# A change to a kernel

A Trainium2 kernel in raw Bass. Each change is traced through the code before it is run; then its result is given, and at the end why.

## The inputs

From the reference program:

~~~python
D_MODEL = 1024
BATCH = 1
SEQ = 256
DEPTH = 1
RET_WIDTH = D_MODEL
RET_HEADS = 8
RET_HEAD_DIM = RET_WIDTH // RET_HEADS
RET_CHUNK = 128
ROPE_BASE = 10000.0
LRU_WIDTH = D_MODEL
LRU_BLOCKS = 8
LRU_BLOCK_DIM = LRU_WIDTH // LRU_BLOCKS
LRU_C = 8.0
CONV_WIDTH = 4
MIX_WIDTH = RET_WIDTH + LRU_WIDTH
IN_SPLITS = (RET_WIDTH, 2 * RET_WIDTH, 3 * RET_WIDTH, 4 * RET_WIDTH, 4 * RET_WIDTH + LRU_WIDTH)
IN_WIDTH = 4 * RET_WIDTH + 2 * LRU_WIDTH
NORM_EPS = 1e-6
DEPTH_2 = 2
CTX_LEN = 256
GRID_W = 64
N_BRANCH = 3
BRANCH_W = D_MODEL // 2
HEAD_DIM = 64
ML_HEADS = 4
ML_HEAD_DIM = BRANCH_W // ML_HEADS
ML_CHUNK = 64
GQA_HEADS = BRANCH_W // HEAD_DIM
GQA_KV_HEADS = 2
GQA_GROUP = GQA_HEADS // GQA_KV_HEADS
NA_HEADS = BRANCH_W // HEAD_DIM
NA_WIN_R = 8
NA_WIN_C = 16
Q_BLOCK = 128
ROPE_THETA = 10000.0
FFN_DIM = ((8 * D_MODEL // 3 + 127) // 128) * 128
CONV_K = 3
EPS = 1e-6
IN_SPLITS_2 = tuple(sum(IN_SIZES[:i + 1]) for i in range(len(IN_SIZES) - 1))
def setup_inputs(seed=0):
    out = dict(first_inputs(seed))
    for name, value in second_inputs(seed + 1).items():
        if name != "x":
            out[name + "_2"] = value
    return out
def setup_inputs(seed=0):
    import zlib
    import numpy as np
    out = dict(_drawn_inputs(seed))
    spreads = {}
    factors = {'conv_b': 2.829,
     'gate_a_b': 34.225,
     'gate_x_b': 23.445,
     'g_post_ffn_2': 2.762,
     'g_ml_out_2': 3.097,
     'g_q_2': 8.0,
     'g_k_2': 8.0,
     'na_rpb_2': 25.557,
     'conv_b_2': 5.458}
    for name, (base, spread) in spreads.items():
        noise = np.random.default_rng([zlib.crc32(name.encode()), seed]).standard_normal(out[name].shape)
        drawn = base * np.exp(spread * noise) if base else spread * noise
        out[name] = jnp.asarray(drawn.astype(out[name].dtype))
    for name, factor in factors.items():
        out[name] = (out[name] * factor).astype(out[name].dtype)
    return out
~~~

## The kernel

This version passes the check below. Parts that the changes do not touch are left out, as marked.

~~~python
from contextlib import ExitStack
import numpy as np
import concourse.bass as bass
from concourse import mybir
F32 = mybir.dt.float32
F32R = mybir.dt.float32r
ACT = mybir.ActivationFunctionType
ALU = mybir.AluOpType
AX = mybir.AxisListType
P = 128
D = 1024
KD = D // P
T = 256
NT = T // P
TT = 2 * T
COLS = 512
# ... lines 17 to 22 stand in the diff
FIRST_MODS, APART = 16, 6
EARLY_MODS = FIRST_MODS + APART
BOTH_MODS = 2 * KD
EPS = 1e-6
HEADS = 8
MH = 4
AH = 8
HD = 64
BW = 512
FF = 2816
FB = FF // P
# ... lines 34 to 69 left out
def chunk(name, l, first, end, tiles=KD):
    return [(name, l, c, k) for c in range(first, end) for k in range(0, tiles, KP)]
def stream():
    out = chunk("w_in", 0, 0, 12)
    for first, end in ((KD, 2 * KD), (0, KD // 2), (KD // 2, KD)):
# ... lines 75 to 93 left out
LAST_OUT = stream().index(("w_out", 0, 0, KD // 2))
# ... lines 95 to 98 left out
    at = [5, 6, 7, 9, 12, 15, 18, 21, 24, 27, 30, 34, 37, 40, 42, 44]
# ... lines 100 to 119 left out
    before = (EARLY_MODS - slot + EARLY_SLOTS - 1) // EARLY_SLOTS
    return slot, before + n // MOD_SLOTS + 1, j - MOD_SLOTS if n >= MOD_SLOTS else slot + EARLY_SLOTS * (before - 1)
def build(nc, wst, mods_in, c_in, x_in, ctx_in, vec_in, tab_in, rot_in, decay_in, gatew_in, rowg_in, gout_in, bias_in, out, plan,
# ... lines 123 to 126 left out
    def sb(name, shape, at, dt=F32):
# ... lines 128 to 134 left out
    R = 96 * KB
# ... lines 136 to 140 left out
    xc = sb("xc", [P, HEADS, T], 40 * KB)
    mix_hi = sb("mix_hi", [P, 2 * KD, T], R, F32R)
    mix_lo = sb("mix_lo", [P, 2 * KD, T], R + 16 * KB, F32R)
    lru_r = sb("lru_r", [P, HEADS, T], R)
# ... lines 145 to 192 left out
    at = [C]
# ... lines 194 to 210 left out
    rs = small("rs", [P, 64])
# ... lines 212 to 224 left out
    lam = sb("lam", [P, 4, HEADS], rows_at)
# ... lines 226 to 311 left out
    raw_loaded = [es.enter_context(nc.semaphore(f"raw_loaded{s}")) for s in range(RING)]
# ... lines 313 to 320 left out
    decay_loaded = es.enter_context(nc.semaphore("decay_loaded"))
# ... lines 322 to 339 left out
        def at(self, key):
            assert planning or (self.name, key) in plan, (self.name, key)
            name, n = plan.get((self.name, key), (self.name, 1))
            return by_name[name], n
# ... lines 344 to 374 left out
    lru_a = Counter("lru_a")
    lru_clamped = Counter("lru_clamped")
    lru_e2 = Counter("lru_e2")
    lru_gated = Counter("lru_gated")
    lru_hi = Counter("lru_hi")
    lru_ix = Counter("lru_ix")
# ... lines 381 to 439 left out
    def take(pe, key, pool="rot"):
# ... lines 441 to 447 left out
    def filled(key):
# ... lines 449 to 461 left out
        last = l == LAYERS - 1
        return int(last), lambda c: slice(T * (c % 2), T * (c % 2) + T) if last else slice(0, TT)
    class Beside:
        def __init__(self, steps, every=1, skip=0):
            self.steps, self.every, self.n = steps, every, -skip
        def slot(self):
            self.n += 1
            if self.n > 0 and int(self.n / self.every) > int((self.n - 1) / self.every):
                next(self.steps, None)
        def finish(self):
            for _ in self.steps:
                pass
# ... lines 474 to 479 left out
        def tell(self, counter, key):
            inc = counter.next(key)
            self.at = counter.name, counter.n
            return inc
# ... lines 484 to 487 left out
        def last(self):
            return by_name[self.at[0]], self.at[1]
        def mark(self, counter, key):
            plan[(counter.name, key)] = self.at
    A, W = Steps("act_chain"), Steps("dve_chain")
    with nc.Block() as block:
        @block.sync
        def _(sp):
# ... lines 496 to 521 left out
            for p in range(NPIECES):
                s = p % RING
                if p >= RING:
                    sp.wait_ge(lo_ready, p - RING + 1)
# ... lines 526 to 537 left out
                if p == 4 * RING - 1:
                    sp.dma_start(decay[:], decay_in).then_inc(decay_loaded, 16)
# ... lines 540 to 547 left out
        def _(pe):
            def gemm(banks, tiles, x_hi, x_lo, weights_stationary, beside=None, inputs=None,
# ... lines 550 to 557 left out
                for some, of in order:
                    for p in some:
# ... lines 560 to 566 left out
                        for key, subs in of:
# ... lines 568 to 582 left out
                            elif p == n - 1 and closes:
                                mm.then_inc(*filled(key))
# ... lines 585 to 608 left out
            for g in range(KD // 2):
# ... lines 610 to 615 left out
                mm.then_inc(*filled(("xT", g)))
            xs = slice(0, T)
            def gate(n):
# ... lines 619 to 623 left out
                mm.then_inc(*filled(("gate", n)))
# ... lines 625 to 628 left out
            def ret_scores(h):
# ... lines 630 to 634 left out
                mm.then_inc(*filled(("rs", h)))
            def ret_out(h):
                pe.wait_ge(*drained_at(("rs", h)))
# ... lines 638 to 642 left out
                mm.then_inc(*filled(("ro", h)))
            def ret_turn(h):
# ... lines 645 to 648 left out
                mm.then_inc(*filled(("ry", h)))
            def norm_T(l, which, gi, pool="rot"):
# ... lines 651 to 654 left out
                for p in range(KD // 2):
# ... lines 656 to 668 left out
                    mm.then_inc(*filled(("nT", l, which, gi, p)))
                if gi and which == "ffn" and l != LAYERS - 1:
                    turn["rot"] -= KD // 2
            def gemm_by_groups(banks, l, which):
                at = pieces[0]
                n = KD // KP
                late = l == 0 and which == "mix"
                held, last_key = {}, banks[-1][0]
                for gi, of in enumerate(groups(l, which)):
                    a, b = of[0] * P, (of[-1] + 1) * P
                    for p in range(n):
# ... lines 680 to 686 left out
                        for key, pool_, subs, stationary in banks:
                            mine = [(oc, wc, xc) for oc, wc, xc in subs if xc.start < b and xc.stop > a]
                            if not mine:
                                continue
                            for oc, wc, xc in mine:
                                x0, x1 = max(a, xc.start), min(b, xc.stop)
                                o = slice(oc.start + x0 - xc.start, oc.start + x1 - xc.start) if stationary else oc
                                for kk in range(KP):
                                    k = p * KP + kk
                                    for t, (w, x) in enumerate(((w_hi, hT_hi), (w_hi, hT_lo), (w_lo, hT_hi))):
# ... lines 697 to 699 left out
                                        wa, xa = w[:, (at + p) % RING, kk, wc], tokens(x, k, slice(x0, x1))
                                        st, mv_ = (wa, xa) if stationary else (xa, wa)
                                        mm = pe.matmul(held[key][:, o], st, mv_, start=opens,
                                                       stop=(k == KD - 1 and t == 2), skip_group_check=True)
                            done = p == n - 1 and all(xc.stop <= b for _, _, xc in subs)
                            if gi == 1 and key == last_key:
                                mm.then_inc(piece_used, 1)
                                if done:
                                    plan[("filled", key)] = ("piece", 0, at + n, at + n)
                            elif done:
                                mm.then_inc(*filled(key))
                                if gi == 0:
                                    b_, count = plan[("filled", key)][1:3]
                                    plan[("filled", key)] = ("bank", b_, count, at + 1)
            def retention_early():
                for s in range(6):
                    if s < 4:
                        ret_scores(s)
                    if 1 <= s <= 4:
                        pe.wait_ge(*drained_at((("in", 4), 1)))
                        ret_out(s - 1)
                    if s >= 2:
                        ret_turn(s - 2)
                    yield
# ... lines 724 to 743 left out
            def out_last():
                at = pieces[0]
                for t in range(NT):
                    for c in range(2):
                        key = (("out", c), t)
                        for p in range(2):
                            n = at + 2 * c + p
                            pieces[0] = max(pieces[0], n + 1)
                            if t == 0:
                                pe.wait_ge(hi_ready, n + 1)
                                pe.wait_ge(lo_ready, n + 1)
                                pe.wait_ge(*drained_at(("ry", 5 + KP * p)))
                            for kk in range(KP):
                                k = 4 + KP * p + kk
                                for i, (w, x) in enumerate(((w_hi, mix_hi), (w_hi, mix_lo), (w_lo, mix_hi))):
                                    mm = pe.matmul(psum(key)[:], x[:, k, t * P:(t + 1) * P], w[:, n % RING, kk, :],
                                                   start=False, stop=(k == KD - 1 and i == 2), skip_group_check=True)
                            if t == NT - 1:
                                mm.then_inc(piece_used, 1)
                        if t == NT - 1:
                            plan[("filled", key)] = ("piece", 0, at + 2 * (c + 1), at + 2 * (c + 1))
                        else:
# ... lines 766 to 772 stand in the diff
            gemm_T(("in", 2), xs, xT_hi, xT_lo)
            first_gates, last_gates = Beside(gates(0, 4), GATE_EVERY), Beside(gates(4, HEADS), GATE_EVERY)
            gemm_T(("in", 3), xs, xT_hi, xT_lo, beside=first_gates)
            first_gates.finish()
            gemm_tok(("in", 4), [0, 1], xT_hi, xT_lo, beside=last_gates)
            last_gates.finish()
            gemm_tok(("in", 5), [0, 1], xT_hi, xT_lo, beside=early)
            for c in (6, 7, 8, 9):
                gemm_T(("in", c), xs, xT_hi, xT_lo, beside=early)
            early.finish()
            for c in (10, 11):
                gemm_tok(("in", c), [0, 1], xT_hi, xT_lo, beside=late)
            for c in range(2):
                gemm_tok(("out", c), [0, 1], mix_hi, mix_lo, beside=late, first_k=KD, closes=False,
                         inputs=None if c else lambda p: lru_y.at(KP * p + KP - 1))
            late.finish()
            for c in range(2):
                if c == 1:
                    norm_T(0, "mix", 0, "ret")
                gemm_tok(("out", c), [0, 1], mix_hi, mix_lo, tiles=4, opens=False, closes=False,
                         inputs=None if c else lambda p: drained_at(("ry", KP * p + KP - 1)))
            out_last()
            for l in range(LAYERS):
# ... lines 796 to 803 left out
                def turn_heads(pool):
                    for t in q_tts:
                        pe.wait_ge(*aq_ready.at((l, t)))
                    for j in range(4):
# ... lines 808 to 810 left out
                        mm.then_inc(*filled(("gqT", l, j)))
# ... lines 812 to 814 left out
                    for j in range(2):
# ... lines 816 to 818 left out
                        mm.then_inc(*filled(("gkT", l, j)))
                        yield
                def attention(kind, v_, prob):
# ... lines 822 to 826 left out
                    def a_scores(h, t):
                        n, cols = keys(t), slice(t * P, (t + 1) * P)
                        ps = [take(pe, (kind, "s", l, h + j, t), "score") for j in range(2)]
                        for i, (q_lo, k_lo) in enumerate(((0, 0), (0, 1), (1, 0))):
                            for j in range(2):
                                mm = pe.matmul(ps[j][:, 0:n], q_of(kind, q_lo, h + j, cols), k_of(kind, k_lo, h + j, n),
                                               start=(i == 0), stop=(i == 2), skip_group_check=True)
                                if i == 2:
                                    mm.then_inc(*filled((kind, "s", l, h + j, t)))
                    def a_turn(h, t):
# ... lines 837 to 840 left out
                        mm.then_inc(*filled((kind, "t", l, h, t)))
                    def a_out(h, t):
# ... lines 843 to 853 left out
                        if h == AH - 2:
                            mm.then_inc(*filled((kind, "o", l, t)))
# ... lines 856 to 867 left out
                gemm_by_groups(first, l, "mix")
                gemm_tok(("aq", l), q_tts, hT_hi, hT_lo)
                pe.wait_ge(*gates_ready.at(l))
                for j in range(2):
# ... lines 872 to 874 left out
                    mm.then_inc(*filled(("gates", l, j)))
# ... lines 876 to 895 left out
                mm.then_inc(*filled(("acol", l)))
                pe.wait_ge(*drained_at((("mv", l), 3)))
                pe.wait_ge(*drained_at(("acol", l)))
                def ml_rows(h):
                    for d in range(2):
# ... lines 901 to 903 left out
                        mm.then_inc(*filled(("mb", l, h, d)))
                def ml_scores(h, s):
# ... lines 906 to 908 left out
                    mm.then_inc(*filled(("ms", l, h, s)))
                def ml_out(h, d):
                    pe.wait_ge(*ml_w_ready.at((l, h)))
                    for g in range(len(q_tts) // 2):
# ... lines 913 to 919 left out
                        mm.then_inc(*filled(("mh", l, h, d, g)))
# ... lines 921 to 951 left out
                def turn_mlstm():
                    pe.wait_ge(*ml_y.at(l))
                    for h in range(MH):
# ... lines 955 to 957 left out
                        mm.then_inc(*filled(("my", l, h)))
# ... lines 959 to 969 left out
                def turn_up():
                    for t in q_tts:
                        pe.wait_ge(*drained_at((("upt", l), t)))
                    for g in range(2):
# ... lines 974 to 978 left out
                        mm.then_inc(*filled((("up", l, 0), g)))
# ... lines 980 to 995 left out
        def _(act):
            a = nc.scalar
            def split_hi(upto):
                while hi_done[0] < min(upto, NPIECES):
                    p = hi_done[0]
                    act.wait_ge(raw_loaded[p % RING], 16 * (p // RING + 1))
                    if p >= RING:
                        act.wait_ge(piece_used, p - RING + 1)
                    used = slice(0, USED_COLS[p])
                    a.activation(w_hi[:, p % RING, :, used], w_raw[:, p % RING, :].rearrange("p (k n) -> p k n", k=KP)[:, :, used],
                                 ACT.Copy).then_inc(hi_ready, 1)
                    hi_done[0] += 1
            def ahead(key):
                split_hi(plan.get(("filled", key), (0, 0, 0, 0))[3] + RING - 1)
            act.dma_start(resid[1][:, 0, :], x_in[:, 0, :]).then_inc(x_loaded[0], 16)
            act.wait_ge(*eps_ready.at(0))
            a.activation(rs[:, 60:61], eps[:], ACT.Sqrt).then_inc(*A.next())
            act.wait_ge(x_loaded[0], 16)
            a.activation(xn1[:, 0, :], resid[1][:, 0, :], ACT.Square, accum_out=ss[:, 0:1]).then_inc(*A.next())
            act.wait_ge(*A.last())
            act.wait_ge(*square_ready.at(0))
            a.activation(rs[:, 0:2], ss[:, 0:2], ACT.Sqrt, scale=1.0 / D, bias=eps[:]).then_inc(*A.tell(root_ready, "b1"))
            act.wait_ge(vec_loaded, 16)
            for g in range(KD // 2):
                split_hi(g + 1)
                act.wait_ge(*filled_at(("xT", g)))
                ps = psum(("xT", g))
                for j in range(2):
                    k = 2 * g + j
                    a.activation(xT_hi[:, k, :], ps[:, j * T:(j + 1) * T], ACT.Copy, scale=V("norm_in_g", k))\
                        .then_inc(*(A.tell(xT_hi_ready, g) if j else A.next()))
            a.activation(lam[:, 0, :], V("lambda", 0, HEADS), ACT.Abs).then_inc(*A.next())
            act.wait_ge(*A.last())
            a.activation(lam[:, 1, :], lam[:, 0, :], ACT.Exp, scale=-1.0).then_inc(*A.next())
            act.wait_ge(*A.last())
            a.activation(lam[:, 2, :], lam[:, 1, :], ACT.Ln, bias=1.0).then_inc(*A.tell(lam_ready, 0))
            split_hi(RING + 1)
            act.wait_ge(c_loaded, 16)
            a.activation(c_rows[:], c_rows[:], ACT.Silu).then_inc(*A.tell(c_ready, 0))
            def lru_in(c):
                for g in range(2):
# ... lines 1037 to 1039 left out
                    for j in range(2):
                        n = 4 * c + 2 * g + j
                        a.activation(xc[:, n, :], psum(key)[:, j * T:(j + 1) * T], ACT.Identity, scale=V("conv_w", 24 + n),
                                     bias=V("conv_b", n)).then_inc(*(A.tell(taps_begun, n // 2) if j else A.next()))
            def lru_gate(n):
                key = ("gate", n)
                ahead(key)
                act.wait_ge(*filled_at(key))
                a.activation(lru_r[:, n, :], psum(key)[:, 0:T], ACT.Sigmoid, bias=V("gate_a_b", n)).then_inc(*A.next())
# ... lines 1049 to 1058 left out
            def silu_T(c):
                for g in range(2):
                    key = (("in", c), g)
                    ahead(key)
                    act.wait_ge(*filled_at(key))
                    b = 4 * (c - 6) + 2 * g
                    a.activation(glT[:, b:b + 2, :], psum(key)[:].rearrange("p (b t) -> p b t", b=2), ACT.Silu)\
                        .then_inc(*A.drain(key))
# ... lines 1067 to 1073 left out
            def ret_sqrt(h, split=True):
                if split:
                    ahead(("ro", h))
                act.wait_ge(*ret_var.at(h))
                a.activation(bnst[:, h % 2, 6:8], bnst[:, 2 + h % 2, 0:2], ACT.Sqrt).then_inc(*A.tell(ret_root, h))
            def ret_mix(h):
                ahead(("ry", h))
                act.wait_ge(*filled_at(("ry", h)))
                a.activation(mix_hi[:, h, :], psum(("ry", h))[:, 0:T], ACT.Copy).then_inc(*A.tell(ret_hi, h))
            def lru_mix(n):
                act.wait_ge(*lru_gated.at(n))
                a.activation(mix_hi[:, HEADS + n, :], xc[:, n, :], ACT.Copy).then_inc(*A.tell(lru_hi, n))
            lru_in(0)
            lru_in(1)
            swap(2, qT, 0)
            for n in range(4):
                lru_gate(n)
            swap(3, kT, 0)
# ... lines 1092 to 1127 stand in the diff
            tok(10, v1, ACT.Copy)
            ret_sqrt(4)
            ret_sqrt(5)
            tok(11, sg, ACT.Silu)
            ret_sqrt(6)
            ret_mix(4)
            ret_sqrt(7)
            ret_mix(5)
            act.wait_ge(*drained_at(("rs", HEADS - 1)))
            act.dma_start(resid[0][:], ctx_in).then_inc(ctx_loaded, 16)
            ret_mix(6)
            ret_mix(7)
            split_hi(LAST_OUT)
            act.wait_ge(ctx_loaded, 16)
            for t in range(NT):
                a.activation(sg[:, t, :], resid[0][:, t, :], ACT.Square, accum_out=ss[:, 56 + t:57 + t]).then_inc(*A.next())
                act.wait_ge(*A.last())
                a.activation(rs[:, 56 + t:57 + t], ss[:, 56 + t:57 + t], ACT.Sqrt, scale=1.0 / D, bias=eps[:])\
                    .then_inc(*A.tell(root_ready, (0, "mix", t)))
            def norm_left(l, which, t):
                act.wait_ge(*A.last())
                act.wait_ge(*inv_ready.at((l, which, t)))
                a.activation(rows_of(l, which, t)[:, 0:COLS], rows_from(l, which, t)[:, 0:COLS], ACT.Copy, scale=ss[:, 4 + t:5 + t])\
                    .then_inc(*A.tell(left_ready, (l, which, t)))
            def norm_root(l, which, t, junk):
                act.wait_ge(*resid_ready.at((l, which, t)))
                a.activation(junk, resid[t // 2][:, t % 2, :], ACT.Square, accum_out=ss[:, 56 + t:57 + t]).then_inc(*A.next())
                act.wait_ge(*A.last())
                a.activation(rs[:, 56 + t:57 + t], ss[:, 56 + t:57 + t], ACT.Sqrt, scale=1.0 / D, bias=eps[:])\
                    .then_inc(*A.tell(root_ready, (l, which, t)))
            def norm_hi(l, which, gi, p):
                act.wait_ge(*hT_tmp_ready.at((l, which, gi, p)))
                if shared(l, which):
                    o = 0 if which == "mix" else 3
                    key, of = ("nT", l, which, gi, p), groups(l, which)[gi]
                    s = 1 - of[0] // 2
                    a.activation(ntmp_pair(l, which, gi, p)[:, 0, :], psum(key)[:, 0:len(of) * P], ACT.Identity,
                                 scale=scol[:, 2 * p, s:s + 1], bias=modT[:, l, 8 * o + 2 * p, s:s + 1]).then_inc(*A.drain(key))
                    act.wait_ge(*A.last())
                a.activation(normed_pair(hT_hi, l, which, gi, p), ntmp_pair(l, which, gi, p), ACT.Copy)\
                    .then_inc(*A.tell(hT_hi_ready, (l, which, gi, p)))
# ... lines 1169 to 1178 stand in the diff
                act.wait_ge(*h1_ready.at((t, c)))
                a.activation(xn1[:, t, cols], resid[1][:, t, cols], ACT.Square, accum_out=ss[:, at:at + 1])\
                    .then_inc(*(A.tell(h1_squares, t) if c else A.next()))
                act.wait_ge(*u1_ready.at((t, c)))
                a.activation(sg[:, t, cols], u1[:, t, cols], ACT.Square, accum_out=ss[:, at + 2:at + 3])\
                    .then_inc(*(A.tell(u1_squares, t) if c else A.next()))
            def out_root(t):
                act.wait_ge(*u1_sum.at(t))
                a.activation(rs[:, 58 + t:59 + t], ss[:, 28 + t:29 + t], ACT.Sqrt, scale=1.0 / D, bias=eps2[:])\
                    .then_inc(*A.tell(root_ready, (0, "mix", 2 + t)))
            def resid_root(t):
                act.wait_ge(*h1_sum.at(t))
                a.activation(rs[:, t:t + 1], ss[:, 26 + t:27 + t], ACT.Sqrt, scale=1.0 / D, bias=eps[:])\
# ... lines 1192 to 1195 left out
            split_hi(LAST_OUT + 5)
            norm_left(0, "mix", 2)
            resid_root(0)
            split_hi(LAST_OUT + 6)
            out_squares(1, 0)
            split_hi(LAST_OUT + 7)
# ... lines 1202 to 1204 left out
            split_hi(LAST_OUT + 8)
            resid_root(1)
            for p in range(KD // 2):
                norm_hi(0, "mix", 1, p)
            def output(l, which, w, tts, nxt):
                for c in range(2):
                    for g, t in enumerate(tts):
# ... lines 1212 to 1217 left out
                        if final:
                            split_hi(after + 2)
                            if two:
                                norm_hi(*nxt, 0, 1)
# ... lines 1222 to 1224 left out
                        if c == 0:
                            if which == "mix" and g == 0:
                                act.wait_ge(*merged_ready.at((l, KD - 1)))
                            a.activation(o[:, 0:COLS], psum(key)[:], ACT.Copy).then_inc(*A.next())
                        act.wait_ge(*A.last())
                        a.activation(junk, psum(key)[:], ACT.Square, accum_out=ss[:, 8 + 2 * t + c:9 + 2 * t + c])\
                            .then_inc(*(A.tell(stat_ready, (l, which, t)) if c else A.drain(key)))
                        if c:
                            if final and not two:
                                norm_hi(*nxt, 0, 0)
                            act.wait_ge(*post_ms.at((l, which, t)))
                            a.activation(rs[:, 4 + t:5 + t], ss[:, 24 + t:25 + t], ACT.Sqrt, scale=1.0 / D, bias=eps[:])\
                                .then_inc(*A.tell(post_root, (l, which, t)))
                            if final:
                                split_hi(after + 3)
                                norm_hi(*nxt, 0, 2 if two else 1)
                                if two:
                                    norm_left(*nxt, tts[-2])
                            if nxt is not None:
                                if g == len(tts) - 2:
                                    split_hi(after + 1)
                                    if two:
                                        split_hi(after + 2)
                                        norm_hi(*nxt, 0, 0)
# ... lines 1249 to 1251 left out
                            if final:
                                if two:
                                    norm_left(*nxt, t)
                                split_hi(after + 4)
                                if not two:
                                    norm_hi(*nxt, 0, 2)
                                for gi, p in ((0, 3), (1, 0), (1, 1), (1, 2), (1, 3)):
                                    norm_hi(*nxt, gi, p)
# ... lines 1260 to 1262 left out
            for l in range(LAYERS):
# ... lines 1264 to 1269 left out
                def slots(keys, evacuate, tiles=KD, beside=None):
# ... lines 1271 to 1278 left out
                def evac_T(key, dst, func=ACT.Copy, scale=1.0, nt=None, beside=None, halves=False):
# ... lines 1280 to 1286 left out
                def evac_tok(key, ts, out_of, func=ACT.Copy, scale=1.0, beside=None):
                    def evacuate(g, key):
                        dst, src = out_of(ts[g], psum(key))
                        a.activation(dst, src, func, scale=scale).then_inc(*A.drain(key))
# ... lines 1291 to 1367 left out
                a.activation(rows[0:G, 3, :], rows[0:G, 2, :], ACT.Exp, scale=-1.0).then_inc(*A.next())
# ... lines 1369 to 1373 left out
                a.activation(rs[:, 8:48], ss[:, 8:48], ACT.Sqrt).then_inc(*A.tell(qk_root, l))
# ... lines 1375 to 1400 left out
                a.activation(acol[:, :, 1, :], acol[:, :, 1, :], ACT.Exp).then_inc(*A.tell(floor_ready, l))
# ... lines 1402 to 1424 left out
                a.activation(rs[:, 8:24], ss[:, 8:24], ACT.Sqrt, scale=4.0).then_inc(*A.tell(ml_root, l))
# ... lines 1426 to 1434 left out
                def merge(b, beside=None):
                    per = 512 // nq
                    def gates(half):
                        def gate(g, key):
# ... lines 1439 to 1474 left out
                def merged_halves(half):
                    for k in range(4 * half, 4 * half + 4):
# ... lines 1477 to 1480 left out
                        a.activation(dst, src, ACT.Copy, scale=0.5).then_inc(*A.tell(merged_hi, (l, k)))
# ... lines 1482 to 1494 left out
                for c in range(FB // 2 + lag):
                    if c < FB // 2:
                        for g in range(4 // per):
# ... lines 1498 to 1502 left out
                            for j in range(per):
                                q = g * per + j
                                blk = 2 * c + q % 2 + (FB if q >= 2 else 0)
                                a.activation(conv[:, q, conv_cols(c)], psum(key)[:, j * nq:(j + 1) * nq], ACT.Identity,
                                             scale=V(f"ffn_w{l}", 2 * FB + blk), bias=V(f"ffn_b{l}", blk))\
# ... lines 1508 to 1510 left out
                    if done >= 0:
# ... lines 1512 to 1514 left out
                        if last and c < FB // 2:
                            split_hi(plan.get(("filled", key), (0, 0, 0, 0))[3] + RING + 1)
# ... lines 1517 to 1522 left out
        def _(dve):
            v = nc.vector
            lo_done = [0]
            def split_lo(upto):
                while lo_done[0] < min(upto, NPIECES):
                    p = lo_done[0]
                    dve.wait_ge(hi_ready, p + 1)
                    used = slice(0, USED_COLS[p])
                    v.tensor_tensor(w_lo[:, p % RING, :, used], w_raw[:, p % RING, :].rearrange("p (k n) -> p k n", k=KP)[:, :, used],
                                    w_hi[:, p % RING, :, used].bitcast(F32), ALU.subtract).then_inc(lo_ready, 1)
                    lo_done[0] += 1
            def ahead(key, more=0):
                split_lo(plan.get(("filled", key), (0, 0, 0, 0))[3] + RING - 1 + more)
# ... lines 1536 to 1543 left out
            v.reciprocal(rs[:, 2:4], rs[:, 0:2]).then_inc(*W.next())
            dve.wait_ge(*W.last())
            for half in range(2):
                cols = slice(half * COLS, (half + 1) * COLS)
                for t in range(NT):
                    v.tensor_scalar(xn1[:, t, cols], resid[1][:, t, cols], rs[:, 2 + t:3 + t], None, ALU.mult)\
                        .then_inc(*(W.tell(xn_ready, ("b1", half)) if t == NT - 1 else W.next()))
            for g in range(KD // 2):
# ... lines 1552 to 1560 left out
            split_lo(RING)
            dve.wait_ge(*lam_ready.at(0))
            v.tensor_scalar(lam[:, 3, :], V("lambda", 0, HEADS), -1.0, 0.0, ALU.mult, ALU.max).then_inc(*W.next())
            dve.wait_ge(*W.last())
            v.tensor_tensor(lam[:, 2, :], lam[:, 2, :], lam[:, 3, :], ALU.add).then_inc(*W.next())
            dve.wait_ge(*W.last())
            v.tensor_scalar(lam[:, 0, :], lam[:, 2, :], -8.0, None, ALU.mult).then_inc(*W.next())
            v.tensor_scalar(lam[:, 1, :], lam[:, 2, :], -16.0, None, ALU.mult).then_inc(*W.tell(lam_scaled, 0))
# ... lines 1569 to 1585 left out
            def mod_ops(n):
                for _ in range(n):
                    next(mods, None)
# ... lines 1589 to 1603 left out
            def conv_pair(i):
                key = (("in", i // 2), i % 2)
                ahead(key)
                dve.wait_ge(*taps_begun.at(i))
                for j in range(3):
                    if j:
                        dve.wait_ge(*W.last())
                    late = 3 - j
                    for n in (2 * i, 2 * i + 1):
                        ps = psum(key)[:, n % 2 * T:n % 2 * T + T - late]
                        v.scalar_tensor_tensor(xc[:, n, late:T], ps, V("conv_w", 8 * j + n), xc[:, n, late:T], ALU.mult, ALU.add)\
# ... lines 1615 to 1623 stand in the diff
                    ahead(("ro", h - 2))
                    dve.wait_ge(*filled_at(("ro", h - 2)))
                v.tensor_tensor(sT[:, h % 2, 0:T], ps[:, 0:T], decay[:, h, :], ALU.mult).then_inc(*W.next())
                v.tensor_tensor(sT[:, h % 2, T:T + P], ps[:, T:T + P], decay[:, h, 0:P], ALU.mult).then_inc(*W.drain(key))
            def ret_stats(h, more=0):
                key = ("ro", h)
                ahead(key, more)
                dve.wait_ge(*filled_at(key))
# ... lines 1632 to 1638 left out
            def ret_norm(h):
                ret_var_of(h)
                ret_normed(h)
            def ret_var_of(h, more=0):
                ret_stats(h, more)
                v.tensor_scalar(bnst[:, 2 + h % 2, 0:2], att[:, 2 * (h % 2):2 * (h % 2) + 2, 1], EPS, None, ALU.add)\
                    .then_inc(*W.tell(ret_var, h))
            def ret_normed(h):
                key = ("ro", h)
                ps = psum(key)
                mu = att[:, 2 * (h % 2):2 * (h % 2) + 2, 0]
                dve.wait_ge(*ret_root.at(h))
                v.reciprocal(bnst[:, 2 + h % 2, 2:4], bnst[:, h % 2, 6:8]).then_inc(*W.next())
                dve.wait_ge(*W.last())
                if h >= 2:
                    ahead(("ry", h - 2))
                    dve.wait_ge(*filled_at(("ry", h - 2)))
                for t in range(NT):
                    v.tensor_scalar(onrm[:, h % 2, t * P:(t + 1) * P], ps[:, t * P:(t + 1) * P], mu[:, t:t + 1],
                                    bnst[:, 2 + h % 2, 2 + t:3 + t], ALU.subtract, ALU.mult)\
                        .then_inc(*(W.drain(key) if t == NT - 1 else W.next()))
# ... lines 1660 to 1663 left out
            def ret_lo(h):
                ahead(("ry", h))
                dve.wait_ge(*ret_hi.at(h))
                v.tensor_tensor(mix_lo[:, h, :], psum(("ry", h))[:, 0:T], mix_hi[:, h, :].bitcast(F32), ALU.subtract)\
                    .then_inc(*W.drain(("ry", h)))
# ... lines 1669 to 1671 left out
            def lru_input(n):
                ahead(("gate", n))
                dve.wait_ge(*drained_at(("gate", n)))
                v.tensor_tensor(lru_i[:, n, :], lru_i[:, n, :], xc[:, n, :], ALU.mult).then_inc(*W.tell(lru_ix, n))
            def lru_gating(n):
                ahead((("in", 6 + n // 4), n % 4 // 2))
                dve.wait_ge(*drained_at((("in", 6 + n // 4), n % 4 // 2)))
                v.tensor_tensor(xc[:, n, :], xc[:, n, :], glT[:, n, :], ALU.mult).then_inc(*W.tell(lru_gated, n))
            def lru_lo(n):
                dve.wait_ge(*lru_hi.at(n))
                v.tensor_tensor(mix_lo[:, HEADS + n, :], xc[:, n, :], mix_hi[:, HEADS + n, :].bitcast(F32), ALU.subtract)\
                    .then_inc(*W.tell(lru_y, n))
            def lru_drive(n):
                v.tensor_tensor(lru_i[:, n:n + 4, :], lru_i[:, n:n + 4, :], xc[:, n:n + 4, :], ALU.mult).then_inc(*W.next())
            def lru_scan(n):
                dve.wait_ge(*W.last())
                dve.wait_ge(*lru_a.at(n))
                v.tensor_tensor_scan(xc[:, n, :], lru_r[:, n, :], lru_i[:, n, :], 0.0, ALU.mult, ALU.add).then_inc(*W.next())
            split_lo(RING + 1)
            dve.wait_ge(*c_ready.at(0))
            mod_ops(2)
# ... lines 1693 to 1696 left out
            mod_ops(2)
# ... lines 1698 to 1701 left out
            mod_ops(2)
            rotated(2, qT, q_ready, 0)
            split_lo(15)
            mod_ops(2)
            split_lo(16)
            for n in range(4):
                lru_input(n)
            mod_ops(2)
            rotated(3, kT, k_ready, 0)
            split_lo(20)
            for n in range(4, HEADS - 1):
                lru_input(n)
            mod_ops(2)
# ... lines 1715 to 1774 stand in the diff
            split_lo(38)
            rotated(8, qT, q_ready, 2)
            split_lo(40)
            mod_ops(2)
            split_lo(41)
            mod_ops(2)
            rotated(9, kT, k_ready, 2)
            split_lo(44)
            mod_ops(2)
            ret_decay(4)
            ret_decay(5)
            ret_norm(4)
            ret_decay(6)
            ret_norm(5)
            mod_ops(1)
# ... lines 1790 to 1794 left out
            ret_decay(7)
            ret_norm(6)
            ret_gate(6)
            ret_lo(4)
            mod_ops(1)
            ret_norm(7)
            ret_gate(7)
            ret_lo(5)
            mod_ops(1)
            ret_lo(6)
            mod_ops(1)
            ret_lo(7)
            mod_ops(2)
            mod_bias(0, 0, 16, 2, EARLY_MODS)
            def norm_gains(l, which):
                o = 0 if which == "mix" else 3
                pre = V(f"g_pre_{which}{l}", 0, KD)
# ... lines 1812 to 1815 left out
                v.tensor_tensor(scol[:, :, 0:n], scol[:, :, 0:n], pre.unsqueeze(2).to_broadcast([P, KD, n]), ALU.mult)\
                    .then_inc(*W.next())
            def post_gains(l, which):
                o = 0 if which == "mix" else 3
                dve.wait_ge(*W.last())
                g_post = V(f"g_post_{which}{l}", 0, KD)
                n = 2 if l == 0 else 1
                v.tensor_tensor(gcol[:, :, 0:n], modT[:, l, 8 * (o + 2):8 * (o + 3), 0:n],
                                g_post.unsqueeze(2).to_broadcast([P, KD, n]), ALU.mult).then_inc(*W.tell(gcol_ready, (l, which)))
            def norm_right(l, which, t):
                dve.wait_ge(*root_ready.at((l, which, t)))
                v.reciprocal(ss[:, 4 + t:5 + t], rs[:, 56 + t:57 + t])\
# ... lines 1828 to 1835 left out
            def norm_tmp(l, which, gi, p):
                o = 0 if which == "mix" else 3
                key = ("nT", l, which, gi, p)
                of = groups(l, which)[gi]
                dve.wait_ge(*filled_at(key))
                s = 1 - of[0] // 2
                tmp = ntmp_pair(l, which, gi, p)
                for j in range(2):
                    k = 2 * p + j
                    if shared(l, which):
                        if j:
                            v.tensor_scalar(tmp[:, j, :], psum(key)[:, j * len(of) * P:(j + 1) * len(of) * P], scol[:, k, s:s + 1],
                                            modT[:, l, 8 * o + k, s:s + 1], ALU.mult, ALU.add)\
                                .then_inc(*W.tell(hT_tmp_ready, (l, which, gi, p)))
                    else:
                        v.tensor_scalar(tmp[:, j, :], psum(key)[:, j * len(of) * P:(j + 1) * len(of) * P], scol[:, k, s:s + 1],
                                        modT[:, l, 8 * o + k, s:s + 1], ALU.mult, ALU.add)\
                            .then_inc(*(W.drain(key) if j else W.next()))
                if not shared(l, which):
                    W.mark(hT_tmp_ready, (l, which, gi, p))
            def norm_lo(l, which, gi, p):
                dve.wait_ge(*hT_hi_ready.at((l, which, gi, p)))
                v.tensor_tensor(normed_pair(hT_lo, l, which, gi, p), ntmp_pair(l, which, gi, p),
                                normed_pair(hT_hi, l, which, gi, p).bitcast(F32), ALU.subtract)\
                    .then_inc(*W.tell(hT_ready, (l, which, gi, p)))
            def norm_second(l, which):
                for p in range(KD // 2):
                    norm_tmp(l, which, 1, p)
                    if p:
                        norm_lo(l, which, 1, p - 1)
                norm_lo(l, which, 1, KD // 2 - 1)
            v.memset(acol[:], 0.0).then_inc(*W.tell(gates_clear, 0))
            norm_gains(0, "mix")
# ... lines 1869 to 1881 stand in the diff
                r = resid[1][:, t, cols]
                v.tensor_tensor(r, psum(key)[:], r, ALU.add).then_inc(*W.drain(key))
                W.mark(h1_ready, (t, c))
                if t == 0 and c == 0:
                    dve.wait_ge(gout_loaded, 16)
                dve.wait_ge(*W.last())
                v.tensor_tensor(u1[:, t, cols], r, gout_row[:, cols], ALU.mult).then_inc(*W.tell(u1_ready, (t, c)))
            def first_sums(t):
# ... lines 1890 to 1900 left out
            def resid_rows(t):
                dve.wait_ge(*root_ready.at(("b1out", t)))
                v.reciprocal(rs[:, 2 + t:3 + t], rs[:, t:t + 1]).then_inc(*W.next())
                dve.wait_ge(*W.last())
                v.tensor_scalar(resid[1][:, t, :], u1[:, t, :], rs[:, 2 + t:3 + t], None, ALU.mult).then_inc(*W.next())
# ... lines 1906 to 1910 left out
            split_lo(LAST_OUT + 5)
            out_sum(1, 0)
            split_lo(LAST_OUT + 6)
            out_sum(1, 1)
            first_sums(1)
            split_lo(LAST_OUT + 7)
            last_sum(1)
            norm_right(0, "mix", 3)
            split_lo(LAST_OUT + 8)
# ... lines 1920 to 1922 left out
            def post(l, which, w, tts, gains, nxt):
                split_lo(piece("w_out_2" if which == "mix" else "w_down", l, 1) + RING - 1)
# ... lines 1925 to 1935 left out
                for g, t in enumerate(tts):
# ... lines 1937 to 1942 left out
                    if final:
                        split_lo(after + 2)
                        if two:
                            norm_lo(*nxt, 0, 1)
                            norm_tmp(*nxt, 0, 2)
                        else:
                            norm_tmp(*nxt, 0, 0)
# ... lines 1950 to 1955 left out
                    if final and two:
                        norm_right(*nxt, tts[-2])
                        split_lo(after + 3)
                        norm_lo(*nxt, 0, 2)
                    elif final:
                        norm_lo(*nxt, 0, 0)
                        norm_tmp(*nxt, 0, 1)
                    dve.wait_ge(*W.last())
                    dve.wait_ge(*post_root.at((l, which, t)))
                    v.reciprocal(ss[:, 28 + t:29 + t], rs[:, 4 + t:5 + t]).then_inc(*W.next())
# ... lines 1966 to 1971 left out
                    if final and two:
                        norm_tmp(*nxt, 0, 3)
                    elif final:
                        norm_lo(*nxt, 0, 1)
                        split_lo(after + 3)
                        norm_tmp(*nxt, 0, 2)
                    if nxt is not None:
                        if g == len(tts) - 2:
                            if two:
                                norm_tmp(*nxt, 0, 0)
# ... lines 1982 to 1995 left out
            for l in range(LAYERS):
# ... lines 1997 to 2025 left out
                v.reciprocal(ss[:, 8:48], rs[:, 8:48]).then_inc(*W.next())
# ... lines 2027 to 2072 left out
                def attention(kind, prob):
# ... lines 2074 to 2091 left out
                    def scale(h, t):
                        dve.wait_ge(*exp_done.at((kind, l, h + 1, t)))
                        c = 32 + t % 2 * AH + h
                        v.reciprocal(rs[:, c:c + 2], ss[:, c:c + 2]).then_inc(*W.next())
                        dve.wait_ge(*W.last())
                        for i in range(2):
                            p_ = prob[:, prob_of(h + i, t), 0:keys(t)]
                            v.tensor_scalar(p_, p_, rs[:, c + i:c + i + 1], None, ALU.mult)                                .then_inc(*W.tell(scaled, (kind, l, h + i, t)))
# ... lines 2100 to 2234 left out
                def ml_norm(h, d):
                    for g in range(len(q_tts) // 2):
# ... lines 2237 to 2242 left out
                        v.tensor_copy(rs[:, 48:50], ps[:, :, P]).then_inc(*W.next())
# ... lines 2244 to 2250 left out
                        v.reciprocal(rs[:, 50:52], rs[:, 52:54]).then_inc(*W.next())
# ... lines 2252 to 2296 left out
                v.reciprocal(ss[:, 8:24], rs[:, 8:24]).then_inc(*W.next())
# ... lines 2298 to 2367 left out
                def branch(b, half, g, per):
# ... lines 2369 to 2373 left out
                    gate = ptmp[:, g * per:(g + 1) * per, t0:TT]
# ... lines 2375 to 2378 left out
                    else:
                        v.scalar_tensor_tensor(gate, gate, 1.0, ps, ALU.add, ALU.mult).then_inc(*W.drain(key))
                        dve.wait_ge(*W.last())
                        v.tensor_tensor(m, m, gate, ALU.add).then_inc(*W.tell(gate_used, (l, b, half, g)))
# ... lines 2383 to 2524 left out
def kernel(**inputs):
# ... lines 2526 to 2556 left out
    plan = {}
# ... lines 2558 to 2562 left out
~~~

## The check

Each version is built for the chip and then run in the instruction-level simulator with its race detector on. The run must end, and the outputs must be finite and agree with the reference within bounds. A version can fail by a data race, a semaphore race, a deadlock, NaN or inf, wrong values, a read of memory that it has not written, or a refusal by the build. The simulator fills memory that was never written with NaN and refuses most reads of bytes that still belong to an earlier tile.

## Change 1, to the kernel above

~~~diff
--- before.py
+++ after.py
@@ -17,6 +17,7 @@
 KP = 2
 RING = 4
 RET_EVERY, RET_SKIP, GA_EVERY, ML_EVERY, GA_SKIP, GATE_EVERY = 4, 2, 1, 1, 6, 2
+EARLY_SKIP = 8
 NA_EVERY, NA_SKIP = (2, 1.8), (18, 8)
 MOD_BLOCKS = 6 * D // P
 MOD_SLOTS, EARLY_SLOTS = 2, 4
@@ -766,7 +767,7 @@
                             mm.then_inc(*filled(key))
                             b, count = plan[("filled", key)][1:3]
                             plan[("filled", key)] = ("bank", b, count, at + 1)
-            early = Beside(retention_early(), RET_EVERY, 0)
+            early = Beside(retention_early(), RET_EVERY, EARLY_SKIP)
             late = Beside(retention_late(), RET_EVERY, RET_SKIP)
             gemm_T(("in", 0), xs, xT_hi, xT_lo, inputs=xT_ready.at)
             gemm_T(("in", 1), xs, xT_hi, xT_lo)
@@ -1092,36 +1093,39 @@
             for n in range(4, HEADS):
                 lru_gate(n)
             act.wait_ge(*lam_scaled.at(0))
+            act.wait_ge(*A.last())
+            print(sorted([(v[3],k[1]) for k,v in plan.items() if k[0]=='filled' and (k[1][0] in('rs','ro','ry','gate') or k[1][0][0]=='in')],key=lambda z:(z[0],str(z[1]))))
             for n in range(HEADS):
-                act.wait_ge(*lru_ix.at(n))
-                a.activation(xc[:, n, :], lru_r[:, n, :], ACT.Exp, scale=lam[:, 1, n:n + 1]).then_inc(*A.tell(lru_e2, n))
+                a.activation(lru_r[:, n, :], lru_r[:, n, :], ACT.Exp, scale=lam[:, 0, n:n + 1]).then_inc(*A.tell(lru_a, n))
                 if n % 4 == 3:
                     split_hi(23 + n // 4)
             act.wait_ge(*A.last())
+            act.wait_ge(*lru_ix.at(HEADS - 1))
+            a.activation(xc[:], lru_r[:], ACT.Square).then_inc(*A.tell(lru_e2, 0))
             tok(4, v1, ACT.Copy)
-            for n in range(HEADS):
-                a.activation(lru_r[:, n, :], lru_r[:, n, :], ACT.Exp, scale=lam[:, 0, n:n + 1]).then_inc(*A.tell(lru_a, n))
-                if n % 4 == 3:
-                    split_hi(25 + n // 4)
+            split_hi(26)
             act.wait_ge(*lru_clamped.at(0))
             a.activation(xc[:], xc[:], ACT.Sqrt, bias=1.0).then_inc(*A.tell(lru_mult, 0))
-            ret_sqrt(0)
             tok(5, sg, ACT.Silu)
-            ret_sqrt(1)
+            split_hi(30)
+            silu_T(6)
+            split_hi(32)
+            ret_sqrt(0, False)
+            split_hi(34)
+            ret_sqrt(1, False)
             ret_mix(0)
-            silu_T(6)
-            ret_sqrt(2)
+            split_hi(36)
+            ret_sqrt(2, False)
             ret_mix(1)
-            split_hi(32)
-            ret_sqrt(3, False)
+            silu_T(7)
             for n in range(4):
                 lru_mix(n)
+            split_hi(37)
+            ret_sqrt(3, False)
             ret_mix(2)
-            silu_T(7)
-            ret_mix(3)
-            split_hi(36)
             for n in range(4, HEADS):
                 lru_mix(n)
+            ret_mix(3)
             act.dma_start(gout_row[:], gout_in).then_inc(gout_loaded, 16)
             swap(8, qT, 2)
             swap(9, kT, 2)
@@ -1169,10 +1173,12 @@
             for t in range(NT):
                 norm_left(0, "mix", t)
             split_hi(LAST_OUT + 2)
-            for p in range(KD // 2):
+            norm_hi(0, "mix", 0, 0)
+            split_hi(LAST_OUT + 3)
+            norm_hi(0, "mix", 0, 1)
+            split_hi(LAST_OUT + 4)
+            for p in (2, 3):
                 norm_hi(0, "mix", 0, p)
-                if p in (1, 2):
-                    split_hi(LAST_OUT + 2 + p)
             def out_squares(t, c):
                 cols = slice(c * COLS, (c + 1) * COLS)
                 at = 8 + 4 * t + c
@@ -1615,9 +1621,9 @@
                             .then_inc(*(W.drain(key) if j == 2 and n % 2 else W.next()))
                 for n in (2 * i, 2 * i + 1):
                     W.mark(conv_ready, n)
-            def ret_decay(h):
+            def ret_decay(h, more=0):
                 key = ("rs", h)
-                ahead(key)
+                ahead(key, more)
                 dve.wait_ge(*filled_at(key))
                 ps = psum(key)
                 if h >= 2:
@@ -1715,60 +1721,63 @@
             lru_input(HEADS - 1)
             split_lo(23)
             mod_ops(2)
-            dve.wait_ge(*lru_e2.at(HEADS - 1))
+            dve.wait_ge(*lru_e2.at(0))
             v.tensor_scalar(xc[:], xc[:], 1.0, -1.0, ALU.min, ALU.mult).then_inc(*W.tell(lru_clamped, 0))
             split_lo(24)
-            dve.wait_ge(decay_loaded, 16)
-            ret_decay(0)
+            mod_ops(1)
+            split_lo(25)
             mod_ops(1)
             split_lo(26)
-            ret_decay(1)
-            ret_var_of(0)
-            mod_ops(1)
-            ret_normed(0)
             dve.wait_ge(*lru_mult.at(0))
             lru_drive(0)
+            split_lo(27)
+            lru_drive(4)
+            split_lo(28)
+            dve.wait_ge(decay_loaded, 16)
+            ret_decay(0, -2)
+            for n in range(4):
+                lru_scan(n)
+            split_lo(29)
+            ret_decay(1, -2)
+            ret_var_of(0, -2)
+            split_lo(30)
+            ret_normed(0)
             for g in range(2):
-                ahead((("in", 5), g))
                 dve.wait_ge(*drained_at((("in", 5), g)))
-            lru_scan(0)
             ret_gate(0)
-            lru_drive(4)
-            ret_decay(2)
-            ret_var_of(1)
-            lru_scan(1)
+            for n in (4, 5):
+                lru_scan(n)
+            split_lo(31)
+            ret_decay(2, -2)
+            ret_var_of(1, -2)
+            lru_scan(6)
             ret_normed(1)
             ret_gate(1)
+            split_lo(32)
             ret_lo(0)
-            for n in (2, 3):
-                lru_scan(n)
-            ret_decay(3)
-            ret_var_of(2)
-            lru_scan(4)
+            lru_scan(7)
+            dve.wait_ge(*W.last())
+            for n in range(4):
+                lru_gating(n)
+            ret_decay(3, -2)
+            split_lo(34)
+            ret_var_of(2, -2)
             ret_normed(2)
             ret_gate(2)
             ret_lo(1)
-            for n in (5, 6, 7):
-                lru_scan(n)
-            dve.wait_ge(*W.last())
-            split_lo(32)
-            ret_var_of(3, 1 - RING)
-            for n in range(2):
+            for n in range(4, HEADS):
                 lru_gating(n)
+            split_lo(35)
+            ret_var_of(3, -2)
+            for n in range(4):
+                lru_lo(n)
             ret_normed(3)
             ret_gate(3)
-            for n in range(2, 4):
-                lru_gating(n)
             ret_lo(2)
-            for n in range(4):
-                lru_lo(n)
-            split_lo(35)
-            ret_lo(3)
             split_lo(36)
             for n in range(4, HEADS):
-                lru_gating(n)
-            for n in range(4, HEADS):
                 lru_lo(n)
+            ret_lo(3)
             mod_ops(2)
             split_lo(37)
             mod_ops(2)
@@ -1869,13 +1878,16 @@
             for t in range(NT):
                 norm_right(0, "mix", t)
             split_lo(LAST_OUT)
-            for p in range(KD // 2):
+            for p in range(2):
                 norm_tmp(0, "mix", 0, p)
-                if p < 2:
-                    split_lo(LAST_OUT + 1 + p)
+                split_lo(LAST_OUT + 1 + p)
                 norm_lo(0, "mix", 0, p)
-                if p >= 2:
-                    split_lo(LAST_OUT + 1 + p)
+            split_lo(LAST_OUT + 3)
+            norm_tmp(0, "mix", 0, 2)
+            split_lo(LAST_OUT + 4)
+            norm_tmp(0, "mix", 0, 3)
+            for p in (2, 3):
+                norm_lo(0, "mix", 0, p)
             def out_sum(t, c):
                 key, cols = (("out", c), t), slice(c * COLS, (c + 1) * COLS)
                 dve.wait_ge(*filled_at(key))
~~~

### Trace

1. The hunks in order.
   - A new constant `EARLY_SKIP = 8`, and `early` built with it. This moves the PE slots of heads 0–3 of retention (banks of "rs", "ro", "ry").
   - ACT: a `print` at build time, a decay exponential in place on `lru_r`, one `Square` into `xc`, then reordered `tok`, `silu_T`, `ret_sqrt`, `ret_mix`, `lru_mix` with explicit `split_hi` counts.
   - ACT, first norm: the `split_hi(LAST_OUT + ...)` calls move between the `norm_hi` calls.
   - DVE: `ret_decay` gains `more`. The LRU and retention order is rebuilt, with `lru_e2.at(0)`.
   - DVE, first norm: `norm_tmp`, `norm_lo` and `split_lo` are interleaved differently.

2. Does the `print` break the build? It reads `v[3]` only for keys whose first part is 'filled'. Every printed entry of that kind has four fields, such as `("bank", b, count, at + 1)`. A key such as `("xT", g)` gives the character 'x' for `k[1][0][0]`, and `(("in", 5), 0)` gives 'in'. No instruction is emitted.

3. Is the decay arithmetic the same? `lam[:, 0]` carries -8 and `lam[:, 1]` carries -16. The old code took exp(-16·s·r); the new one squares exp(-8·s·r), the same quantity. DVE still applies `ALU.min, ALU.mult` by 1 and -1, and ACT takes `Sqrt` with `bias=1.0`, so the argument is at least 0. Squaring adds about one rounding near 1, which in sqrt(1-a²) is a few 1e-4 at worst. The old direct exponential had rounding of the same order.

4. Are its reads and writes ordered? The added `act.wait_ge(*A.last())` covers the sigmoid writes of `lru_r` before the in-place `Exp`. The wait after the loop covers all eight before `Square` reads them. `xc` is overwritten after `lru_ix.at(HEADS - 1)`, the last `lru_input` read on DVE, and after ACT has seen every gate filled, which ends the PE reads. DVE clamps after `lru_e2.at(0)`, and `tell(lru_e2, 0)` supplies that key. `lru_scan` still waits `lru_a.at(n)`.

5. `mix_hi` starts at R, and so does `lru_r`: `ret_mix(h)` overwrites `lru_r[:, h]`. Can it precede scan h? `ret_mix(0)` waits for "ry" 0, which follows `ret_gate(0)`, after scans 0–3 on DVE. `ret_mix(1)` follows `ret_gate(1)`, after scan 6. `ret_mix(2)` and `ret_mix(3)` follow scan 7. The overlap is covered.

6. Scans: both `lru_drive` calls precede scan 0, which waits `W.last()`, a later tick. After scan 7 a `dve.wait_ge(*W.last())` precedes the gating of 0–3, and the gating of 4–7 comes later still. `lru_mix(n)` waits `lru_gated`, and `lru_lo(n)` waits `lru_hi`. `mod_ops` totals match: two single calls before and after. The placement of `glT`, which `silu_T(6)` now fills earlier, is in left-out lines.

7. Where do the PE steps fall? Each `w_in` chunk is four pieces, so in 5 is 20–23, in 6 is 24–27, in 7 is 28–31 and in 8 is 32–35. The slot call is left out; two keys per piece gives 8 slots per gemm, which fits `GATE_EVERY` of 2 with four gates. With n starting at -8, steps come at slots 12, 16, 20, 24, 28 and 32: after pieces 25, 27, 29, 31, 33 and 35. Recorded positions are then 26, 28, 30, 32, 34 and 36.

8. Split rule: `split_hi(N)` needs piece_used N-4 and raw piece N-1, which needs lo_ready N-4. First trips: ACT `split_hi(24)` needs in 4 done. DVE reaches lo 24 after the clamp. `split_hi(26)` needs 22 used, and lo 23 allows it. `tok(5)` needs in 5, which lo 24 allows. DVE then reaches lo 26 on those halves, and `lru_mult` comes from ACT before `tok(5)`. `split_hi(30)` needs 26 used, covered by lo 26.

9. Middle: `silu_T(6)` needs in 6 finished, so lo 28. DVE takes 27 and 28 from hi 30. If step 1 (slot 16) precedes the last matmul of in 6, its `ret_out(0)` needs rs 0 drained. `ret_decay(0, -2)` asks only lo 27. DVE next reaches lo 29, `ret_var_of(0, -2)` (lo 29) and lo 30, then waits for `ret_root(0)`. ACT needs `split_hi(32)`: 28 used, raw from lo 28. No cycle. `split_hi(34)` needs 30 used; step 2 there needs `ret_gate(0)`, which follows root 0, already given.

10. Later: `ret_decay(2, -2)` asks lo 31, and its `ahead(("ro", 0))` also 31. `ret_normed(1)` needs root 1, after `split_hi(34)`. `ret_lo(0)` asks lo 33, within hi 34, and `ret_mix(0)` precedes `split_hi(36)`. That one needs 32 used, and DVE passed `split_lo(32)` before `ret_lo(0)`. `ret_decay(3, -2)` asks 33 and `ret_lo(1)` asks 35, within 36.

11. Last trips: `ret_var_of(3, -2)` asks 35 and needs ro 3, after piece 33, with lo 35 already given. ACT passes `silu_T(7)` and `lru_mix(0..3)` on gated data, and `split_hi(37)` needs 33 used. `ret_lo(2)` asks lo 37, within hi 37. `ret_mix(3)` asks hi 39: 35 used, raw from lo 35. `ret_lo(3)` asks 39 after it. The chain closes.

12. Double buffers: `ret_decay(2)` reuses `sT[0]` after ro 0 is filled. `ret_normed(2)` waits ry 0 before `onrm[0]`. `ret_sqrt(2)` follows `ret_var(2)`, issued on DVE after `ret_normed(0)` read `bnst[0]`. All hold.

13. First norm: DVE writes tmp 2 and tmp 3 before lo 2. With two `ntmp_pair` buffers, which `norm_second` already needs for its group, tmp 2 follows lo 0 and tmp 3 follows lo 1. ACT's `norm_hi` of each pair waits `hT_tmp_ready`, hence comes later too.

14. Does `split_hi(LAST_OUT + 3)` before `norm_hi(0, "mix", 0, 1)` deadlock? It needs piece LAST_OUT - 2 used, which PE reaches only after `norm_T(0, "mix", 0, "ret")` fills four banks. With three or four "ret" banks, draining nT 0 suffices. With two, nT 3 would wait on nT 1. The pool size is left out. Eight banks less the four held by "out" leave room for four, so no fault follows from printed lines.

15. Forecast: no printed line yields a race or a cycle. The riskiest new accesses are the in-place `lru_r` and `xc` writes, closed by `act.wait_ge(*lru_ix.at(HEADS - 1))` and the `A.last()` waits. The leading residual risk is a hang at the first norm or in the tight split counts. A pass is the expected result.

Verdict before the run: it passes the check (chance of passing: 68 in 100).

### Result

The version deadlocked.

~~~text
DeadlockException: Deadlock detected!
simulate(): machine quiescent with 7 timeline(s) still parked — deadlock:
  Core 0: ACT waits for SP, SP waits for DVE, DVE waits for ACT.
  Core 0: ACT is stuck at I-12224 (EventSemaphore, just before kernel.py:1006): raw_loaded2 (Sem118) is 144 and must be >= 160. SP I-257 (DMACopy, kernel.py:527) would add 16, but comes 1 instruction after I-255, where SP is stuck; 79 more instructions would add to it.
  Core 0: SP is stuck at I-255 (DMACopy, kernel.py:546): mod_used (Sem146) is 8 and must be >= 9. DVE I-15283 (TensorScalarPtr, kernel.py:1587) would add 1, but comes 4 instructions after I-15277, where DVE is stuck; 93 more instructions would add to it.
  Core 0: DVE is stuck at I-15277 (TensorTensor, kernel.py:1537): hi_ready (Sem120) is 38 and must be >= 39. ACT I-12225 (Activation, kernel.py:1006) would add 1, but comes 1 instruction after I-12224, where ACT is stuck; 317 more instructions would add to it.
  Core 0: PL is stuck at I-18973 (EventSemaphore): barrier_Pool_Activation_PE_DVE_SP_gather (Sem96) is 0 and must be >= 4. ACT I-18964 (Drain, just after kernel.py:1268) would add 1, but comes 1645 instructions after I-12224, where ACT is stuck; 3 more instructions would add to it.
  Core 0: PE is stuck at I-2156 (EventSemaphore, just before kernel.py:577): hi_ready (Sem120) is 38 and must be >= 39. ACT I-12225 (Activation, kernel.py:1006) would add 1, but comes 1 instruction after I-12224, where ACT is stuck; 317 more instructions would add to it.
~~~

## Trying a fix

ACT needs `raw_loaded2` at 160, which is piece 38 (ring slot 2, tenth load). SP queues that load one instruction behind a DMA that waits for `mod_used` 9. DVE has given 8 and would give the ninth shortly after I-15277, but there it waits for `hi_ready` 39, which only ACT's split of piece 38 supplies. `EARLY_SKIP` records ("ry", 3) at about piece 36, so `ahead` in `ret_lo(3)` now asks for lo 36 + 4 - 1 = 39, before the following `mod_ops(2)`. The sixteen mod steps taken earlier match the 8, likely two steps per count. Giving count nine before DVE asks for lo 39 would break this cycle. Swapping `ret_lo(3)` with that `mod_ops(2)` does so and keeps the later retention slots; `ret_mix(3)` on ACT can stay.

~~~diff
--- before.py
+++ after.py
@@ -1778,6 +1778,6 @@
             for n in range(4, HEADS):
                 lru_lo(n)
+            mod_ops(2)
             ret_lo(3)
-            mod_ops(2)
             split_lo(37)
             mod_ops(2)
~~~

After the swap DVE raises `mod_used` to 9 with lo 38 or less done; SP then loads piece 38, ACT reaches hi 39 and `ret_mix(3)`, and `ret_lo(3)` can follow. The ninth modulation needs no new piece, and no buffer or count changes. A second hang may be hidden later, at the reordered first norm, whose "ret" pool size is left out, or a left-out wait may tie `mod_ops` differently. A pass is still more likely. Chance of passing: 77 in 100.

The patched version passed the check.

The run bears out the cycle through `mod_used` and shows no second hang; the patched version was not run on a chip. The swap cures the fault, since DVE's release now comes before its demand for piece 38. It gives up only the earlier place of `ret_lo(3)` and keeps the later retention slots. That two steps make one count was a guess at left-out lines, as marked. The print stays, harmless.

## Why change 1 failed

An in-order engine must not wait for a load that is queued behind one which its own later instruction releases. The rule comes from the code and the message.

Before the change "ry" 3 was recorded at about 32, so `ret_lo(3)` asked for about 35, which the `split_lo(35)` in front of it had already given. `mod_ops(2)` then preceded `split_lo(37)`. A chip would hang too (not run): the Trainium skill's hang page names unsatisfiable semaphore waits as a cause.

The trace in hindsight. Step 11 went wrong in its conclusion: "`ret_mix(3)` asks hi 39: 35 used, raw from lo 35 ... The chain closes." The numbers 36 and 39 were right. But step 8's rule took `piece_used` and `lo_ready` as all that gates a raw piece, as if SP carried only weight pieces. Step 6 checked `mod_ops` only by total ("`mod_ops` totals match"), not against what each split needs.

The printed code hinted otherwise: DVE places `mod_ops(2)` before `split_lo(37)` and again before `split_lo(38)`, while the moved `ret_lo(3)` jumps to 39 ahead of both. The printed list `at = [5, 6, 7, ..., 34, 37, 40, ...]` likely gives the modulation loads' places among the pieces, with 37 just before piece 38.

Steps 14 and 15 put the hang risk at the first norm or in the split counts. The patched version keeps the changed norm lines and passed, so the first norm was no fault in the check. Step 15's suspicion of the split counts was sound: DVE and ACT both stood inside a split, at piece 38.

To carry over. When a shifted schedule raises the piece count that an `ahead` call demands, recount every load queued in order before that piece, other streams' included, and check that the waiting engine's releases for them come earlier in its own program.
